# A change to a kernel

A Trainium2 kernel in raw Bass. Each change is traced through the code before it is run; then its result is given, and at the end why.

## The inputs

From the reference program:

~~~python
D_MODEL = 1024
BATCH = 1
SEQ = 1024
DEPTH = 1
MIX_WIDTH = D_MODEL
HG_HEADS = 4
HG_DK = 128
HG_DV = 128
HG_KEY_WIDTH = HG_HEADS * HG_DK
HG_VAL_WIDTH = HG_HEADS * HG_DV
HG_CHUNK = 64
ATT_HEADS = 8
ATT_KV_HEADS = 2
ATT_GROUP = ATT_HEADS // ATT_KV_HEADS
ATT_HD = 64
ATT_Q_WIDTH = ATT_HEADS * ATT_HD
ATT_KV_WIDTH = ATT_KV_HEADS * ATT_HD
WINDOW = 128
ATT_BLOCK = 128
HG_COLS = 2 * HG_KEY_WIDTH + 2 * HG_VAL_WIDTH
ATT_COLS = ATT_Q_WIDTH + 2 * ATT_KV_WIDTH
IN_COLS = HG_COLS + ATT_COLS
D_FF = 2816
CONV_W = 3
EPS = 1e-6
POOL_WINDOWS = (2, 4, 8, 16)
N_POOL_GROUPS = len(POOL_WINDOWS)
POOL_GROUP_DIM = D_MODEL // 8
POOL_W = N_POOL_GROUPS * POOL_GROUP_DIM
FOX_HEADS = 8
FOX_HEAD_DIM = 64
FOX_W = FOX_HEADS * FOX_HEAD_DIM
Q_BLOCK = 128
OFF_POOL = 0
OFF_Q = OFF_POOL + POOL_W
OFF_K = OFF_Q + FOX_W
OFF_V = OFF_K + FOX_W
OFF_F = OFF_V + FOX_W
OFF_GP = OFF_F + FOX_HEADS
OFF_GF = OFF_GP + D_MODEL
IN_W = OFF_GF + D_MODEL
N_MEM = 256
X_HEADS = 4
def setup_inputs(seed=0):
    out = dict(first_inputs(seed))
    for name, value in second_inputs(seed + 1).items():
        if name != "x":
            out[name + "_2"] = value
    return out
def setup_inputs(seed=0):
    import zlib
    import numpy as np
    out = dict(_drawn_inputs(seed))
    spreads = {}
    factors = {'b_attn': 3.208,
     'hg_norm_w': 4.715,
     'sinks': 8.0,
     'norm_ffn_w': 3.562,
     'conv_b': 4.933,
     'conv_b_2': 8.0}
    for name, (base, spread) in spreads.items():
        noise = np.random.default_rng([zlib.crc32(name.encode()), seed]).standard_normal(out[name].shape)
        drawn = base * np.exp(spread * noise) if base else spread * noise
        out[name] = __import__('jax').numpy.asarray(drawn.astype(out[name].dtype))
    for name, factor in factors.items():
        out[name] = (out[name] * factor).astype(out[name].dtype)
    return out
~~~

## The kernel

This version passes the check below. Parts that the changes do not touch are left out, as marked.

~~~python
from contextlib import ExitStack
import concourse.bass as bass
from concourse import mybir
F32 = mybir.dt.float32
F32R = mybir.dt.float32r
BF16 = mybir.dt.bfloat16
I32 = mybir.dt.int32
U8 = mybir.dt.uint8
ALU = mybir.AluOpType
ACT = mybir.ActivationFunctionType
AX = mybir.AxisListType
P = 128
T = 1024
D = 1024
KT = D // P
HALF = 512
# ... lines 17 to 19 left out
NBLK = T // P
# ... lines 21 to 23 left out
HG = 4
LEVELS = 7
# ... lines 26 to 34 left out
PCOL = {}
for _t, _rows in enumerate(PARAM_ROWS):
    _at = 0
    for _name, _n in _rows:
# ... lines 39 to 44 stand in the diff
        return w.rearrange("o (k p) n -> p (o k) n", p=P)
    w_in, w_out, w_gate, w_up = (tiles(a[n]) for n in ("w_in", "w_out", "w_gate", "w_up"))
    w_in2, w_up2 = (tiles(a[n]) for n in ("w_in_2", "w_up_2"))
    w_pool, w_fox, w_mix = (tiles(a[n]) for n in ("w_pool_br_2", "w_fox_br_2", "w_mix_out_2"))
    w_xq, w_xkv, w_xo = (tiles(a[n]) for n in ("w_xq_2", "w_xkv_2", "w_xo_2"))
    def cols(w, base, step, n=CH):
        return lambda i: w[:, :, bass.ds(i * step + base, n)]
# ... lines 52 to 83 left out
        for slot, _ in chunks:
            used[slot] += iters
    return out
def program(nc, a, out):
# ... lines 88 to 101 left out
    with ExitStack() as ctx:
        def sb(name, shape, dt=F32):
            return ctx.enter_context(nc.sbuf_tensor(name, shape, dt))
        def sem(name):
            return ctx.enter_context(nc.semaphore(name))
        def dram(name, shape):
            return nc.dram_tensor(name, shape, F32, kind="Internal").ap()
        def two_names(name, shape):
            at = (nc.sbuf_base + 31) // 32 * 32
            t = sb(name, shape, F32R)
# ... lines 112 to 115 left out
        raw = [sb(f"raw{s}", [P, 2048]) for s in range(2)]
# ... lines 117 to 119 left out
        wl = tuple(WL[:, s * 2048:(s + 1) * 2048] for s in range(3))
        wh2f, wl2f = WHf[:, 2 * 2048:3 * 2048], WLf[:, 2 * 2048:3 * 2048]
        SC = sb("SC", [P, 6144])
# ... lines 123 to 129 stand in the diff
        lvl = sb("lvl", [P, LEVELS, P], U8)
        small = sb("small", [P, 104])
        natural = sb("natural", [P, 32])
# ... lines 133 to 141 left out
        PS = ctx.enter_context(nc.psum_tensor("PS", [P, 8, HALF], F32))
        def pair(n):
            return PS[:, 2 * n:2 * n + 2, :].rearrange("p b n -> p (b n)")
        def sc(at, n):
            return SC[:, at:at + n]
        def half(h):
            return slice(h * HALF, (h + 1) * HALF)
        def pc(name, j=0):
            t, at, _ = PCOL[name]
# ... lines 151 to 157 left out
        v1 = dram("v1", (T, 512))
# ... lines 159 to 165 left out
        mv = dram("mv", (MEM, 512))
        act_rows = dram("act_rows", (DFF, T))
        raw_loaded = [sem(f"raw_loaded{s}") for s in range(3)]
# ... lines 169 to 175 stand in the diff
        passed = {e.engine: sem(f"passed_{n}") for n, e in (("act", nc.scalar), ("dve", nc.vector), ("pool", nc.gpsimd), ("sp", nc.sync))}
        shared = {}
        class Count:
            def __init__(self, semaphore, base):
                self.sem, self.base = semaphore, base
            def __call__(self, value):
                return self.sem, self.base + value
        def counter(name, total):
            if name not in shared:
                shared[name] = [sem(name), 0]
            semaphore, base = shared[name]
            shared[name][1] += total
            return Count(semaphore, base)
# ... lines 189 to 226 left out
        class Enter(Stage):
# ... lines 228 to 238 left out
            def load(self, sp, q):
                sp.dma_start(XN[:, 2 * q:2 * q + 2, :], a["x"].rearrange("o (b p) n -> p (o b) n", p=P)[:, 2 * q:2 * q + 2, :])\
                  .then_inc(self.x_loaded[q].sem, 16)
            def load_memory(self, sp):
                sp.dma_start(MN, a["mem_2"].rearrange("o (b p) n -> p (o b) n", p=P)).then_inc(mem_loaded.sem, 16)
            def turned(self, h, k):
# ... lines 245 to 259 left out
            def scalar(self, act):
                prow = PR.rearrange("p (t n) -> p t n", t=4)
                act.wait_ge(consts_ready, 1)
                for t, names in enumerate(PARAM_ROWS):
                    for name, n in names:
                        _, at, _ = PCOL[name]
# ... lines 266 to 289 left out
                act.wait_ge(consts_ready, N_CONSTS)
                for h in range(2):
# ... lines 292 to 297 left out
                    for b in (4 * h + 2, 4 * h + 3):
                        act.activation(XN[:, b, :], XN[:, b, :], ACT.Copy, scale=natural[:, 20 + b:21 + b]).then_inc(self.by_act.sem, 1)
# ... lines 300 to 333 left out
            def tensor(self, pe):
                pe.wait_ge(consts_ready, N_CONSTS)
                self.raw_tiles(pe, 0, range(KT))
                pe.wait_ge(*self.prm_loaded(16 * (N_PARAM_DMAS + 2)))
                for t in range(4):
                    pe.transpose(PS[:, 6, t * P:(t + 1) * P], PR[:, t * P:(t + 1) * P], ident[:])
# ... lines 340 to 351 left out
            def vector(self, dve):
                n = [0]
                def done(ins):
                    n[0] += 1
# ... lines 356 to 375 stand in the diff
                    dve.wait_ge(*self.rs(h + 1))
                    for b in (4 * h, 4 * h + 1):
                        dve.tensor_scalar(XN[:, b, :], XN[:, b, :], natural[:, 20 + b:21 + b], None, ALU.mult).then_inc(self.by_dve.sem, 1)
                def low(h):
                    for k in range(KT):
                        dve.wait_ge(*self.hi[h](k + 1))
                        dve.scalar_tensor_tensor(out=UL[:, k, half(h)], in0=PS[:, self.bank(h, k), :], scalar=pc("norm_mix_w", k),
                                                 in1=UH[:, k, half(h)].bitcast(F32), op0=ALU.mult, op1=ALU.subtract).then_inc(self.lo[h].sem, 1)
                raw(0, range(KT))
                dve.wait_ge(*self.p_full(1))
                done(dve.tensor_copy(prm[:].rearrange("p t n -> p (t n)"), PS[:, 6, :]))
# ... lines 387 to 390 left out
                low(0)
# ... lines 392 to 395 left out
                _, at, _ = PCOL["lb_logits"]
# ... lines 397 to 411 left out
        class HalfNorm:
# ... lines 413 to 418 left out
                def s(what, total):
                    return [counter(f"half_{what}{h}", total) for h in range(2)]
# ... lines 421 to 529 left out
            def add(self, dve, h, k):
# ... lines 531 to 572 left out
            def low(self, dve, h, k):
# ... lines 574 to 652 left out
        class FFN(Stage):
            GROUPS = FG - 1
# ... lines 655 to 712 left out
            def halves(self, g):
                return (0, 1) if g < 2 else (1, 0)
# ... lines 715 to 770 left out
            def taps(self, g, f, col0):
                def col(name, base):
                    t, at, _ = PCOL[name]
# ... lines 774 to 888 left out
            def scalar(self, act):
# ... lines 890 to 908 left out
                def gate_tap(g, f):
                    _, _, w2, b = self.taps(g, f, 0)
# ... lines 911 to 917 left out
                def up_taps(g):
                    if not self.second:
                        return
                    for f in self.halves(g):
                        _, _, w2, b = self.taps(g, f, 22)
# ... lines 923 to 1007 left out
            def vector(self, dve):
# ... lines 1009 to 1050 left out
                def gate(g, f):
                    w0, w1, _, _ = self.taps(g, f, 0)
                    older(self.g[f], self.tokens_of(0, f), w0, w1, self.tap, self.at(g, f), self.c1, self.c2)
                def up_conv(g, f):
                    w0, w1, _, _ = self.taps(g, f, 22)
# ... lines 1056 to 1188 left out
            def sync(self, sp):
# ... lines 1190 to 1212 left out
                def load_acts(n):
                    last = 2 * self.GROUPS - 1
# ... lines 1215 to 1267 left out
            def gpsimd(self, pool):
                def units(c):
# ... lines 1270 to 1277 left out
                    def low(j):
# ... lines 1279 to 1292 left out
                def rows(n):
# ... lines 1294 to 1301 left out
                    for j in range(5):
# ... lines 1303 to 1305 left out
                        if j:
                            cols = slice((j - 1) * HALF, j * HALF)
                            pool.wait_ge(*self.rows_hi(4 * n + j))
                            ins = pool.tensor_tensor(wl[slot][:, cols], raw[n % 2][:, cols], wh[slot][:, cols].bitcast(F32), ALU.subtract)
# ... lines 1310 to 1316 left out
        class First(Stage):
# ... lines 1318 to 1333 left out
            def setup(self):
                c = counter
                n = sum(self.parts(what) for what, _, _, _ in self.CHUNKS)
# ... lines 1337 to 1341 left out
                release("in1_fq", 1, self.h_full, 4, 0)
                at = 0
                for what, _, seg, pos in self.CHUNKS:
# ... lines 1345 to 1351 stand in the diff
                self.fk, self.lnf, self.scan = s("fk"), s("lnf"), s("scan")
                self.dd, self.ex, self.mr, self.pl, self.pr = s("dd"), s("ex"), s("mr"), s("pl"), s("pr")
                self.e0, self.q0, self.de, self.ke, self.ee = s("e0"), s("q0"), s("de"), s("ke"), s("ee")
                self.tk, self.kc, self.kv, self.st, self.oo = s("tk"), s("kc"), s("kv"), s("st"), s("oo")
                self.sq, self.ss, self.l2, self.r2, self.n1, self.n2, self.hi, self.lo = (
                    s(x) for x in ("sq", "ss", "l2", "r2", "n1", "n2", "hi", "lo"))
                self.o_stored, self.o_loaded = s("o_stored"), s("o_loaded")
                def x(j):
                    return XTf[:, j * T:(j + 1) * T]
                self.q, self.v, self.b, self.k, self.KE, self.KET, self.o = (x(j) for j in range(7))
                self.E = [x(7), sc(T, T)]
                self.M = [sc(5 * T, T), sc(2 * T, T)]
                self.ST, self.Q0, self.S = sc(0, T), sc(3 * T, T), sc(4 * T, T)
                self.F = self.E[1]
                self.R = self.S
                self.ends = sm[:, 0:NBLK]
                self.g, self.f = aHf[:, 0, :], aHf[:, 1, :]
                self.level = [PS[:, 4, :], PS[:, 5, :]]
# ... lines 1370 to 1377 left out
                self.wK = [self.KE, self.KET]
                self.wV = self.E[0]
                self.vz = aLf[:, 1, :]
# ... lines 1381 to 1386 stand in the diff
                        if h == 0:
                            pe.wait_ge(w_ready[pos], use("in1_fq", pos, 0) + 2)
                        H, L = weights(pos, KT)
# ... lines 1390 to 1395 left out
            def products(self, pe):
                n = 0
                for what, _, seg, pos in self.CHUNKS:
# ... lines 1399 to 1444 left out
            def sums(self, pe, h):
                pe.wait_ge(*self.sq(h + 1))
                pe.wait_ge(*self.kc(h + 1))
                if h == HG - 1:
                    pe.wait_ge(*self.wV_ready(1))
                for x in range(2):
                    mm = pe.matmul(pair(1)[:, half(x)], ones[:], self.o[:, half(x)], start=True, stop=True)
                mm.then_inc(self.ss.sem, 1)
            def head_step(self, pe, h, p):
                def c(t, n):
                    return t[:, n * P:(n + 1) * P]
                if p == 0:
                    pe.wait_ge(*self.fk(h * 2 + 2))
                    pe.wait_ge(*self.q_loaded(h * 16 + 16))
                    if h:
                        pe.wait_ge(*self.kc(h))
                    else:
                        pe.wait_ge(*self.m_lo(KT))
                    for n in range(NBLK):
                        mm = pe.matmul(c(pair(1), n), c(self.k, n), c(self.q, n), start=True, stop=True)
# ... lines 1465 to 1477 stand in the diff
                    self.sums(pe, h - 1)
                if p == 3:
                    pe.wait_ge(*self.ke(h + 1))
                    pe.wait_ge(*(self.l2(h) if h else self.pr(1)))
                    for n in range(NBLK):
                        mm = pe.transpose(c(pair(1), n), c(self.KE, n), ident[:])
# ... lines 1484 to 1490 stand in the diff
                        mm = pe.matmul(c(pair(3), n), c(self.KET, n), c(self.v, n), start=True, stop=True)
                    mm.then_inc(self.kv.sem, 1)
                if p == 8:
                    pe.wait_ge(*self.pr(h * 8 + 8))
                    pe.wait_ge(*self.st(h * 7 + 7))
                    pe.wait_ge(*self.q0(h + 1))
                    for n in range(NBLK):
                        mm = pe.matmul(c(pair(3), n), c(self.v, n), c(self.ST, n), start=True, stop=n == 0)
                        if n:
                            mm = pe.matmul(c(pair(3), n), c(self.S, n), c(self.Q0, n), start=False, stop=True)
                    mm.then_inc(self.oo.sem, 1)
            SPREAD = 3
            def scores_at(self, u):
                return pair(2) if u <= self.SPREAD else pair(2 * (u % 2))
            def window_keys(self, b):
                return (0, 1) if b == 0 else (b - 1, 2)
            def turn_values(self, pe):
                pe.wait_ge(*self.vz_done)
                pe.wait_ge(*self.kc(HG))
                for n in range(NBLK):
                    mm = pe.transpose(pair(1)[:, n * P:(n + 1) * P], self.vz[:, n * P:(n + 1) * P], ident[:])
                mm.then_inc(self.wV_turned.sem, 1)
            def window(self, pe, products):
                def scores(u):
                    g, b = u // 8, u % 8
                    k0, nk = self.window_keys(b)
                    if b == 0:
                        pe.wait_ge(*self.w_loaded[g](64))
                    if u == 0:
                        pe.wait_ge(*self.pr(HG * 8))
# ... lines 1521 to 1526 left out
                    for i in range(4):
                        r, t = i // 2, i % 2
                        rows = slice(r * 64, (r + 1) * 64)
# ... lines 1530 to 1532 left out
                def turn(u):
                    k0, nk = self.window_keys(u % 8)
# ... lines 1535 to 1540 left out
                def values(u):
                    g, b = u // 8, u % 8
                    k0, nk = self.window_keys(b)
# ... lines 1544 to 1580 left out
            def scalar(self, act):
# ... lines 1582 to 1587 left out
                for j, (z, func, scale) in enumerate(((zf1, ACT.Sigmoid, 1.0), (zf1, ACT.Sigmoid, 1.0), (zq1, ACT.Copy, HG_SCALE), (zq1, ACT.Copy, HG_SCALE))):
# ... lines 1589 to 1591 left out
                    act.activation(sc(j * T, T), pair(j), func, scale=scale).then_inc(self.h_done.sem, 1)
                    act.wait_ge(*self.h_done(j + 1))
                    store(j, z[(j % 2) * P:(j % 2 + 1) * P, :], sc(j * T, T), "ffqq"[j] + str(j % 2))
                def evacuations():
                    n, tile = 0, 0
                    for what, i, seg, pos in self.CHUNKS:
                        for part in range(self.parts(what)):
# ... lines 1599 to 1625 left out
                            if what in ("mk", "mv") or not first:
                                act.wait_ge(*self.q_done(n))
                                rows = slice(f * P, (f + 1) * P)
                                vt = v1.rearrange("(t p) n -> p t n", p=P)
                                if what in ("f", "g", "q", "a"):
                                    store(j, {"f": zf1, "g": zg1, "q": zq1, "a": aq1}[what][rows, :], z, what + str(f))
                                elif what == "v":
                                    store(j, vt[:, 2 * part - 2:2 * part + 2, i * CH:(i + 1) * CH], z.rearrange("p (t n) -> p t n", t=4), f"v{i}{part // 2}")
# ... lines 1634 to 1641 left out
                def load(dst, src, loaded, *names):
                    for name in names:
                        act.wait_ge(*stored[name])
                    act.dma_start(dst, src).then_inc(loaded.sem, 16)
# ... lines 1646 to 1653 stand in the diff
                    act.activation(self.E[0], self.F if h else self.E[0], ACT.Ln).then_inc(self.lnf.sem, 1)
                evacuated = evacuations()
                for n in range(self.AHEAD):
                    if n == 1:
                        for k in range(KT):
# ... lines 1659 to 1661 left out
                            act.activation(UM[0][:, k, :], self.memory_tile(k), ACT.Copy, scale=pc("mem_g_2", k)).then_inc(self.m_hi.sem, 1)
                    if n == 2:
                        load(self.KE, zf1[0:P, :], self.f_loaded, "f0")
                        load_rows(self.q, zq1, 0, self.q_loaded, "q")
# ... lines 1666 to 1674 left out
                def squares(h):
# ... lines 1676 to 1678 left out
                    act.activation(self.o, pair(3), ACT.Square).then_inc(self.sq.sem, 1)
                def log_of_sums(h):
                    act.wait_ge(*self.ss(h + 1))
                    act.activation(self.R, pair(1), ACT.Ln, bias=eps, scale=1.0 / P).then_inc(self.l2.sem, 1)
# ... lines 1683 to 1685 left out
                def head_step(h, p):
                    def decay(l):
                        act.wait_ge(*self.dd(h * 14 + 2 * (l + 1)))
                        act.activation(self.E[l % 2], self.E[l % 2], ACT.Exp).then_inc(self.ex.sem, 1)
                    if p == 0:
# ... lines 1691 to 1694 left out
                        act.wait_ge(*self.scan(h * 8 + 8))
                        act.activation(self.ends.rearrange("p (n t) -> p n t", t=1),
                                       self.b.rearrange("p (n t) -> p n t", n=NBLK)[:, :, P - 1:P], ACT.Exp).then_inc(self.e0.sem, 1)
                        act.activation(self.Q0, self.b, ACT.Exp).then_inc(self.e0.sem, 1)
                        act.wait_ge(*self.de(h + 1))
                        act.activation(self.KE, self.KE, ACT.Exp).then_inc(self.ee.sem, 1)
                    if p == 1:
                        decay(1)
                        if h + 1 < HG:
                            act.wait_ge(*self.fk(h * 2 + 2))
                            load_rows(self.f, zf1, h + 1, self.f_loaded, "f")
# ... lines 1706 to 1709 left out
                        decay(2)
                    if p == 3:
                        decay(3)
                    if p == 4:
                        act.wait_ge(*self.tk(h + 1))
                        act.activation(self.KET, pair(1), ACT.Copy).then_inc(self.kc.sem, 1)
                        decay(4)
                    if p == 5:
                        if h:
                            act.wait_ge(*self.n2(h))
                            act.dma_start(o1[(h - 1) * P:h * P, :], self.o).then_inc(self.o_stored.sem, 16)
                        load_rows(self.g, zg1, h, self.g_loaded, "g")
# ... lines 1722 to 1724 left out
                    if p == 7 and h + 1 < HG:
                        act.wait_ge(*self.mr(h * LEVELS + LEVELS))
                        act.wait_ge(*self.q0(h + 1))
                        load_rows(self.q, zq1, h + 1, self.q_loaded, "q")
                    if h == HG - 1:
# ... lines 1730 to 1735 left out
                        if p == 8:
                            act.wait_ge(*self.mr(HG * LEVELS))
# ... lines 1738 to 1740 left out
                            act.activation(self.wV, pair(1), ACT.Copy).then_inc(self.wV_ready.sem, 1)
# ... lines 1742 to 1753 left out
                last = HG - 1
# ... lines 1755 to 1764 left out
                def turned(u):
# ... lines 1766 to 1771 left out
                    act.activation(sc((3 + u % 2) * T, n), pair(1)[:, 0:n], ACT.Copy).then_inc(self.pt_done.sem, 1)
                def high(u):
                    g, b = u // 8, u % 8
                    act.wait_ge(*self.wo_full(u + 1))
                    act.activation(UH[:, 4 + 2 * g:6 + 2 * g, b * P:(b + 1) * P], PS[:, 6 + u % 2, 0:CH].rearrange("p (t n) -> p t n", t=2),
                                   ACT.Copy).then_inc(self.wo_hi.sem, 1)
                for t in range(16 + 4):
# ... lines 1779 to 1784 left out
                    if t in self.HEADS_AT:
                        h = self.HEADS_AT.index(t)
                        act.wait_ge(*self.o_loaded(16))
                        act.activation(UH[:, h, :], ULf[:, h, :], ACT.Copy).then_inc(self.o_hi.sem, 1)
                    if t == 1:
                        root(last)
                    if t == 4:
                        act.wait_ge(*self.n2(HG))
                        act.activation(UH[:, last, :], self.o, ACT.Copy).then_inc(self.hi.sem, 1)
                    if t == 0:
                        log_of_sums(last)
                    if t < self.SPREAD:
                        next(evacuated)
                    if t == self.SPREAD:
                        load_queries(2)
                        load_queries(3)
                        act.wait_ge(*self.o_stored(16 * last))
                        act.dma_start(ULf[:, 0:last, :], o1.rearrange("(k p) t -> p k t", p=P)).then_inc(self.o_loaded.sem, 16)
            def columns(self, what, u):
                return sm[:, what * 8 + (u % 2) * 4:what * 8 + (u % 2) * 4 + 4]
            def vector(self, dve):
                for k in range(KT):
                    dve.wait_ge(*self.m_hi(k + 1))
                    dve.scalar_tensor_tensor(out=UM[1][:, k, :], in0=self.memory_tile(k), scalar=pc("mem_g_2", k), in1=UM[0][:, k, :].bitcast(F32),
                                             op0=ALU.mult, op1=ALU.subtract).then_inc(self.m_lo.sem, 1)
# ... lines 1810 to 1815 stand in the diff
                                             op0=ALU.mult, op1=ALU.mult).then_inc(self.n1.sem, 1)
                def gated(h):
                    dve.wait_ge(*self.n1(h + 1))
                    dve.wait_ge(*self.g_loaded(h * 16 + 16))
                    dve.tensor_tensor(self.o, self.o, self.g, ALU.mult).then_inc(self.n2.sem, 1)
                def head_step(h, p):
                    def exponents(l):
                        m = 64 >> l
                        b0, b1 = halves(self.b, m)
                        e0, e1 = halves(self.E[l % 2], m)
                        ref = b0[:, :, m - 1:m].to_broadcast([P, T // (2 * m), m])
                        if l >= 2:
                            dve.wait_ge(*self.mr(h * LEVELS + (l - 1)))
                        dve.tensor_tensor(e0, ref, b0, ALU.subtract).then_inc(self.dd.sem, 1)
# ... lines 1830 to 1853 stand in the diff
                            dve.wait_ge(*self.mr(h * LEVELS))
# ... lines 1855 to 1861 stand in the diff
                            s = slice(n * P, (n + 1) * P)
                            dve.tensor_tensor_scan(self.b[:, s], ones[:], self.E[0][:, s], 0.0, ALU.mult, ALU.add).then_inc(self.scan.sem, 1)
# ... lines 1864 to 1881 stand in the diff
                        decayed(p - 1)
                    if 2 <= p:
                        placed(p - 2)
                    if p == 2:
                        dve.wait_ge(*self.ee(h + 1))
                        dve.tensor_tensor(self.KE, self.k, self.KE, ALU.mult).then_inc(self.ke.sem, 1)
                        dve.wait_ge(*self.e0(h * 2 + 2))
# ... lines 1889 to 1895 left out
                    if p == 7:
                        dve.wait_ge(*self.kv(h + 1))
                        for n in range(NBLK - 1):
                            s0, s1 = slice(n * P, (n + 1) * P), slice((n + 1) * P, (n + 2) * P)
                            if n == 0:
                                dve.tensor_copy(self.S[:, s1], pair(3)[:, s0]).then_inc(self.st.sem, 1)
                            else:
                                dve.wait_ge(*self.st(h * 7 + n))
                                dve.scalar_tensor_tensor(out=self.S[:, s1], in0=self.S[:, s0], scalar=self.ends[:, n:n + 1],
                                                         in1=pair(3)[:, s0], op0=ALU.mult, op1=ALU.add).then_inc(self.st.sem, 1)
# ... lines 1906 to 1909 left out
                def maximum(u):
# ... lines 1911 to 1929 left out
                    dve.tensor_tensor(pairs(es), pairs(nm), by_parity(psink), ALU.add).then_inc(self.m_ready.sem, 1)
                def divide(u):
# ... lines 1932 to 1934 left out
                    dve.tensor_tensor(den, den, es, ALU.add).then_inc(self.p_ready.sem, 1)
# ... lines 1936 to 1942 left out
                def low(u):
# ... lines 1944 to 1946 left out
                    dve.tensor_tensor(t, PS[:, 6 + u % 2, 0:CH].rearrange("p (t n) -> p t n", t=2),
                                      UH[:, 4 + 2 * g:6 + 2 * g, b * P:(b + 1) * P].bitcast(F32), ALU.subtract).then_inc(self.wo_lo.sem, 1)
                last = HG - 1
                for t in range(16 + 4):
# ... lines 1951 to 1958 left out
                    if t == 5:
                        dve.wait_ge(*self.hi(1))
                        dve.tensor_tensor(UL[:, last, :], self.o, UH[:, last, :].bitcast(F32), ALU.subtract).then_inc(self.lo.sem, 1)
# ... lines 1962 to 1967 left out
        class Second(Stage):
# ... lines 1969 to 2100 left out
            def scores(self, pe, u):
# ... lines 2102 to 2111 left out
                for c in range(0, n, HALF):
                    e = min(c + HALF, n)
                    for r in range(2):
                        rows = slice(r * 64, (r + 1) * 64)
# ... lines 2116 to 2171 left out
            def scalar(self, act):
# ... lines 2173 to 2228 left out
                def turned(u, i):
# ... lines 2230 to 2292 left out
            def load(self, act, j):
                s = j % 2
                act.dma_start(self.Q[s], zqk[j * P:(j + 1) * P, :]).then_inc(self.loaded[s].sem, 16)
                act.dma_start(self.K[s], zqk[(4 + j) * P:(5 + j) * P, :]).then_inc(self.loaded[s].sem, 16)
                for r in range(2):
                    act.dma_start(self.bias[s][r], fnc[2 * j + r, :].partition_broadcast(P)).then_inc(self.loaded[s].sem, 16)
            def vector(self, dve):
# ... lines 2300 to 2312 left out
                def done(ins):
                    n[0] += 1
                    ins.then_inc(self.pool_steps.sem, 1)
                    dve.wait_ge(*self.pool_steps(n[0]))
# ... lines 2317 to 2332 left out
                def turned(u, i):
# ... lines 2334 to 2372 left out
        class Branches(Stage):
# ... lines 2374 to 2378 left out
                def s(what, n):
                    return self.count(what, n)
# ... lines 2381 to 2410 left out
            def load(self, act, n):
                i, pos, f = n // 8, n // 4 % 2, n % 4
                if n >= 4:
                    act.wait_ge(*(self.free(n - 3) if (n - 4) // 4 % 2 == 0 else self.used((n - 4) // 8 * 4 + f + 1)))
                if n == 0:
                    act.wait_ge(*self.second.o_full(32))
                    for j in range(2):
                        act.wait_ge(*self.second.zst[j](16 * 18))
                act.dma_start(sc(f * T, T), zgate[i * HALF + pos * D + f * P:i * HALF + pos * D + (f + 1) * P, :]).then_inc(self.loaded[f].sem, 16)
# ... lines 2420 to 2441 left out
            def vector(self, dve):
                second = self.second
                def low(k):
# ... lines 2445 to 2462 left out
        class Chain(Stage):
# ... lines 2464 to 2648 left out
            def scalar(self, act):
# ... lines 2650 to 2685 left out
                def turned(g):
# ... lines 2687 to 2748 left out
            def vector(self, dve):
# ... lines 2750 to 2782 left out
                def turned(g):
# ... lines 2784 to 2787 left out
                def low(g):
# ... lines 2789 to 2854 left out
        class Closing:
# ... lines 2856 to 2904 left out
            def finish(self, dve, b):
                dve.wait_ge(*self.rstd_ready(b + 1))
                dve.wait_ge(*self.ffn.y_free(2 * b + 2))
                if b == 0:
                    dve.wait_ge(*self.turned_act(NBLK))
                    dve.wait_ge(*self.turned_dve(NBLK))
                r = (UHf, ULf)[b // 4][:, 2 * (b % 4):2 * (b % 4) + 2, half(0)]
                x = XT[:, b, :].rearrange("p (a n) -> p a n", a=2)
                for i in ((0, 1) if b == 7 else (slice(0, 2),)):
                    dve.scalar_tensor_tensor(out=x[:, i], in0=x[:, i], scalar=natural[:, 16 + b:17 + b], in1=r[:, i], op0=ALU.mult, op1=ALU.add)\
                       .then_inc(self.done.sem, 1)
            def store(self, sp):
                for b in range(NBLK):
                    for i, at in enumerate((half(0), half(1)) if b == 7 else (slice(0, T),)):
                        sp.wait_ge(*self.done(b + i + 1))
                        sp.dma_start(out[b * P:(b + 1) * P, at], XT[:, b, at]).then_inc(self.st[(b + i) % 4].sem, 16)
                for j in range(4):
                    sp.wait_ge(*self.st[j](48 if j == 0 else 32))
# ... lines 2923 to 2941 left out
        def _(sp):
# ... lines 2943 to 2970 left out
        def _(pool):
            n = 0
            def const(ins):
                ins.then_inc(consts_ready, 1)
            prow = ULf[:, 7, half(1)]
            const(pool.memset(prow, 0.0))
            for s in range(3):
                pool.sem_inc(w_ready[s], 1)
            const(pool.memset(ident[:], 0.0))
            const(pool.memset(ones[:], 1.0))
            const(pool.memset(bmask[:].rearrange("p a n -> p (a n)"), 0.0))
            const(pool.memset(eps, EPS))
# ... lines 2983 to 2991 stand in the diff
                                     pattern=[[1, P]], channel_multiplier=-1))
            const(pool.affine_select(out=bmask[:, 1, :], in_=bmask[:, 1, :], compare_op=ALU.is_ge, fill=NEG, base=0,
# ... lines 2994 to 2999 stand in the diff
                    for pos, (slot, src) in enumerate(chunks):
                        ap = src(i)
# ... lines 3002 to 3011 left out
                        for j in range(5):
# ... lines 3013 to 3015 left out
                            if j:
                                cols = slice((j - 1) * n, j * n)
                                pool.wait_ge(hi_done[slot], u * 4 + j)
                                low = pool.tensor_tensor(wl[slot][:, cols], raw[slot % 2][:, cols], wh[slot][:, cols].bitcast(F32), ALU.subtract)
                        low.then_inc(w_ready[slot], 1)
# ... lines 3021 to 3037 left out
        def _(pe):
            run(pe, "tensor", pe_stage)
        @block.scalar
        def _(act):
            run(act, "scalar", act_stage)
        @block.vector
        def _(dve):
# ... lines 3045 to 3059 left out
~~~

## The check

Each version is built for the chip and then run in the instruction-level simulator with its race detector on. The run must end, and the outputs must be finite and agree with the reference within bounds. A version can fail by a data race, a semaphore race, a deadlock, NaN or inf, wrong values, a read of memory that it has not written, or a refusal by the build. The simulator fills memory that was never written with NaN and refuses most reads of bytes that still belong to an earlier tile.

## Change 1, to the kernel above

~~~diff
--- before.py
+++ after.py
@@ -39,6 +39,7 @@
         PCOL[_name] = (_t, _at, _n)
         _at += _n
 N_CONSTS = 28
+N_MASK_STEPS = 3
 N_PARAM_DMAS = sum(len(r) for r in PARAM_ROWS)
 def weight_segments(a):
     def tiles(w):
@@ -123,7 +124,8 @@
         aH, aHf = two_names("aH", [P, 2, T])
         aL, aLf = two_names("aL", [P, 2, T])
         prm = sb("prm", [P, 4, P])
-        ident = sb("ident", [P, P])
+        both_ident = sb("both_ident", [P, 2 * P])
+        ident, turned_ident = both_ident[:, 0:P], both_ident[:, P:2 * P]
         ones = sb("ones", [P, P])
         bmask = sb("bmask", [P, 3, P], BF16)
         identb = sb("identb", [P, P], BF16)
@@ -169,7 +171,7 @@
         hi_done = [sem(f"hi_done{s}") for s in range(3)]
         w_ready = [sem(f"w_ready{s}") for s in range(3)]
         pe_stage, act_stage, dve_stage = sem("pe_stage"), sem("act_stage"), sem("dve_stage")
-        consts_ready = sem("consts_ready")
+        consts_ready, masks_ready = sem("consts_ready"), sem("masks_ready")
         released = {}
         def release(seg, pos, counter, first, each):
             released[seg, pos] = (counter, first, each)
@@ -356,20 +358,10 @@
                     ins.then_inc(self.v.sem, 1)
                     dve.wait_ge(*self.v(n[0]))
                 dve.wait_ge(consts_ready, N_CONSTS)
-                at = aLf[:, 1, :]
-                si, ti, xi = (at[:, j * P:(j + 1) * P].bitcast(I32) for j in range(3))
-                xf, tri, lm = (at[:, j * P:(j + 1) * P] for j in range(3, 6))
-                done(dve.tensor_tensor(xi, si, ti, ALU.bitwise_xor))
-                done(dve.tensor_copy(xf, xi))
-                done(dve.tensor_tensor(tri, ti, si, ALU.is_gt))
-                done(dve.tensor_tensor(xf, xf, tri, ALU.mult))
-                for l in range(LEVELS):
-                    m = float(1 << l)
-                    done(dve.tensor_scalar(tri, xf, m, None, ALU.is_ge))
-                    done(dve.scalar_tensor_tensor(out=lm, in0=xf, scalar=2 * m, in1=tri, op0=ALU.is_lt, op1=ALU.mult))
-                    done(dve.tensor_copy(lvl[:, l, :], lm))
                 def raw(h, ks):
                     for k in ks:
+                        if h == 1 and k == 0:
+                            dve.wait_ge(masks_ready, N_MASK_STEPS + 1)
                         dve.wait_ge(*self.raw_full(KT * h + k + 1))
                         dve.tensor_copy(self.turned(h, k), PS[:, self.raw_bank(h, k), :]).then_inc(self.raw_done.sem, 1)
                 def scale(h):
@@ -1345,7 +1337,7 @@
                     at += self.parts(what)
                     release(seg, pos, self.q_full, at, 0)
                 self.m_full, self.m_hi, self.m_lo = c("half_acc1", KT), c("half_hi0", KT), c("half_lo0", KT)
-                per_head = {"f_loaded": 16, "q_loaded": 16, "v_loaded": 16, "g_loaded": 16, "fk": 2, "scan": 8, "dd": 14, "ex": 7, "mr": 7, "pl": 8, "pr": 8, "e0": 2}
+                per_head = {"f_loaded": 16, "q_loaded": 16, "v_loaded": 32, "g_loaded": 16, "fk": 2, "scan": 8, "dd": 14, "ex": 7, "mr": 7, "pl": 8, "pr": 8, "e0": 2}
                 def s(what):
                     return c("hgrn_" + what, HG * per_head.get(what, 1))
                 self.f_loaded, self.q_loaded, self.v_loaded, self.g_loaded = s("f_loaded"), s("q_loaded"), s("v_loaded"), s("g_loaded")
@@ -1381,6 +1373,10 @@
                 self.vz_done = self.q_done(36)
                 self.wP = [self.E[1], self.M[1], self.ST]
                 self.wPT = [[sc((3 + j) * T + i * HALF, HALF) for i in range(2)] for j in range(2)]
+            def lower(self, l):
+                return self.M[l % 2][:, 0:HALF]
+            def upper(self, l):
+                return self.M[l % 2][:, HALF:T]
             def first_tiles(self, pe):
                 for h in range(2):
                     for pos in range(2):
@@ -1465,13 +1461,11 @@
                     mm.then_inc(self.pl.sem, 1)
                 if 1 <= p <= LEVELS:
                     l = p - 1
-                    m = 64 >> l
                     pe.wait_ge(*self.mr(h * LEVELS + (l + 1)))
                     if l >= 2:
                         pe.wait_ge(*self.pr(h * 8 + l))
-                    for n in range(NBLK):
-                        upper = c(self.M[l % 2], n).rearrange("p (g h m) -> p g h m", h=2, m=m)[:, :, 1, :]
-                        mm = pe.matmul(self.level[l % 2][:, n * 64:(n + 1) * 64], c(self.M[l % 2], n), upper, start=True, stop=True)
+                    for i in range(NBLK // 2):
+                        mm = pe.matmul(c(self.level[l % 2], i), c(self.lower(l), i), c(self.upper(l), i), start=True, stop=True)
                     mm.then_inc(self.pl.sem, 1)
                 if p == 1 and h:
                     pe.wait_ge(*self.pr(h * 8 + 1))
@@ -1484,7 +1478,7 @@
                     mm.then_inc(self.tk.sem, 1)
                 if p == 4:
                     pe.wait_ge(*self.kc(h + 1))
-                    pe.wait_ge(*self.v_loaded(h * 16 + 16))
+                    pe.wait_ge(*self.v_loaded(h * 32 + 32))
                     if h:
                         pe.wait_ge(*self.n1(h))
                     for n in range(NBLK):
@@ -1646,8 +1640,10 @@
                 def load_rows(dst, src, h, loaded, what):
                     load(dst, src[h * P:(h + 1) * P, :], loaded, what + str(h))
                 def load_values(h):
-                    load(self.v.rearrange("p (c n) -> p c n", c=NBLK), v1.rearrange("(c p) n -> p c n", p=P)[:, :, h * P:(h + 1) * P],
-                         self.v_loaded, f"v{h // 2}0", f"v{h // 2}1")
+                    for turned in range(2):
+                        rows = v1.rearrange("(c a p) n -> a p c n", a=2, p=P)[turned, :, :, h * P:(h + 1) * P]
+                        load(self.v.rearrange("p (c a n) -> p c a n", a=2, n=P)[:, :, turned, :], rows,
+                             self.v_loaded, f"v{h // 2}0", f"v{h // 2}1")
                 def logarithm(h):
                     act.wait_ge(*self.fk(h * 2 + 1))
                     act.wait_ge(*(self.mr(h * LEVELS) if h else self.fk(2)))
@@ -1810,6 +1806,10 @@
                 def halves(t, m):
                     v = t.rearrange("p (n h m) -> p n h m", h=2, m=m)
                     return v[:, :, 0, :], v[:, :, 1, :]
+                def evens(t):
+                    return t.rearrange("p (n t) -> p n t", n=NBLK)[:, 0::2, :]
+                def odds(t):
+                    return t.rearrange("p (n t) -> p n t", n=NBLK)[:, 1::2, :]
                 def normed(h):
                     dve.wait_ge(*self.r2(h + 1))
                     dve.scalar_tensor_tensor(out=self.o, in0=pair(3), scalar=pc("hg_norm_w"), in1=self.R,
@@ -1830,24 +1830,25 @@
                         dve.tensor_tensor(e1, b1, ref, ALU.subtract).then_inc(self.dd.sem, 1)
                     def decayed(l):
                         m = 64 >> l
-                        e0, e1 = halves(self.E[l % 2], m)
-                        m0, m1 = halves(self.M[l % 2], m)
-                        k0, _ = halves(self.k, m)
+                        _, e1 = halves(self.E[l % 2], m)
                         _, q1 = halves(self.q, m)
+                        k, e0 = (t.rearrange("p (i a g h m) -> p i a g h m", a=2, h=2, m=m, i=NBLK // 2) for t in (self.k, self.E[l % 2]))
+                        low = self.lower(l).rearrange("p (i g h m) -> p i g h m", h=2, m=m, i=NBLK // 2)
                         dve.wait_ge(*self.ex(h * LEVELS + (l + 1)))
                         if l >= 2:
                             dve.wait_ge(*self.pl(h * 8 + l))
-                        dve.tensor_tensor(m0, k0, e0, ALU.mult)
-                        dve.tensor_tensor(m1, q1, e1, ALU.mult).then_inc(self.mr.sem, 1)
+                        dve.tensor_tensor(low[:, :, :, 0, :], k[:, :, 0, :, 0, :], e0[:, :, 0, :, 0, :], ALU.mult)
+                        dve.tensor_tensor(low[:, :, :, 1, :], k[:, :, 1, :, 1, :], e0[:, :, 1, ::-1, 0, ::-1], ALU.mult)
+                        dve.tensor_tensor(self.upper(l).rearrange("p (n m) -> p n m", m=m), q1, e1, ALU.mult).then_inc(self.mr.sem, 1)
                     def placed(l):
                         m = 64 >> l
-                        g = P // (2 * m)
+                        n, g = NBLK // 2, P // m
                         dve.wait_ge(*self.pl(h * 8 + (l + 2)))
                         dve.wait_ge(*self.pr(h * 8 + (l + 1)))
-                        mask = lvl[:, 6 - l:7 - l, :].rearrange("p o (g h m) -> p o g h m", h=2, m=m)[:, :, :, 1, :]
-                        st = self.ST.rearrange("p (n g h m) -> p n g h m", n=NBLK, h=2, m=m)[:, :, :, 1, :]
-                        dve.copy_predicated(st, mask.to_broadcast([P, NBLK, g, m]),
-                                            self.level[l % 2].rearrange("p (n g m) -> p n g m", n=NBLK, m=m)).then_inc(self.pr.sem, 1)
+                        mask = lvl[:, l, 0:g].rearrange("p (o g z) -> p o g z", o=1, z=1)
+                        st = self.ST.rearrange("p (n g h m) -> p n g h m", n=n, h=2, m=m)[:, :, :, 1, :]
+                        dve.copy_predicated(st, mask.to_broadcast([P, n, g, m]),
+                                            self.level[l % 2].rearrange("p (n g m) -> p n g m", n=n, m=m)).then_inc(self.pr.sem, 1)
                     if p == 0:
                         dve.wait_ge(*self.f_loaded(h * 16 + 16))
                         if h:
@@ -1855,7 +1856,8 @@
                         F = self.F if h else self.E[0]
                         dve.tensor_scalar(F, self.f if h else self.KE, omlb[:, h:h + 1], lb[:, h:h + 1], ALU.mult, ALU.add).then_inc(self.fk.sem, 1)
                         dve.wait_ge(*self.fk(h * 2 + 1))
-                        dve.tensor_scalar(self.k, F, -1.0, 1.0, ALU.mult, ALU.add).then_inc(self.fk.sem, 1)
+                        dve.tensor_scalar(evens(self.k), evens(F), -1.0, 1.0, ALU.mult, ALU.add)
+                        dve.tensor_scalar(odds(self.k), odds(F)[:, :, ::-1], -1.0, 1.0, ALU.mult, ALU.add).then_inc(self.fk.sem, 1)
                         dve.wait_ge(*self.fk(h * 2 + 2))
                         dve.wait_ge(*self.lnf(h + 1))
                         for n in range(NBLK):
@@ -1864,18 +1866,19 @@
                         dve.wait_ge(*self.scan(h * 8 + 8))
                         exponents(0)
                         bc = self.b.rearrange("p (n t) -> p n t", n=NBLK)
-                        dve.tensor_tensor(self.KE.rearrange("p (n t) -> p n t", n=NBLK),
-                                          bc[:, :, P - 1:P].to_broadcast([P, NBLK, P]), bc, ALU.subtract).then_inc(self.de.sem, 1)
+                        last = bc[:, :, P - 1:P].to_broadcast([P, NBLK, P])
+                        dve.tensor_tensor(evens(self.KE), last[:, 0::2], evens(self.b), ALU.subtract)
+                        dve.tensor_tensor(odds(self.KE), last[:, 1::2], odds(self.b)[:, :, ::-1], ALU.subtract).then_inc(self.de.sem, 1)
                         if h == 0:
-                            dve.wait_ge(*self.v_loaded(16))
+                            dve.wait_ge(*self.v_loaded(32))
                         exponents(1)
                     if p == 1:
                         dve.wait_ge(*self.pl(h * 8 + 1))
                         if h:
                             dve.wait_ge(*self.oo(h))
-                        dve.tensor_tensor(self.ST.rearrange("p (n t) -> p n t", n=NBLK),
-                                          pair(1).rearrange("p (n t) -> p n t", n=NBLK),
-                                          ident[:].rearrange("p (o t) -> p o t", o=1).to_broadcast([P, NBLK, P]), ALU.mult).then_inc(self.pr.sem, 1)
+                        n = NBLK // 2
+                        dve.tensor_tensor(self.ST.rearrange("p (n t) -> p n t", n=n), pair(1).rearrange("p (n t) -> p n t", n=n),
+                                          both_ident[:].rearrange("p (o t) -> p o t", o=1).to_broadcast([P, n, 2 * P]), ALU.mult).then_inc(self.pr.sem, 1)
                         if h == 0:
                             dve.wait_ge(*self.q_loaded(16))
                     if 1 <= p <= LEVELS:
@@ -2983,9 +2986,10 @@
             const(pool.memset(eps_squared, EPS * EPS))
             for t in range(16):
                 const(pool.memset(invt[:, t:t + 1], 1.0 / (t + 1)))
-            const(pool.iota(aLf[:, 1, 0:P].bitcast(I32), pattern=[[0, P]], base=0, channel_multiplier=1))
-            const(pool.iota(aLf[:, 1, P:2 * P].bitcast(I32), pattern=[[1, P]], base=0, channel_multiplier=0))
-            pool.wait_ge(consts_ready, 23)
+            const(pool.memset(turned_ident, 0.0))
+            pool.wait_ge(consts_ready, 22)
+            const(pool.affine_select(out=turned_ident, in_=turned_ident, compare_op=ALU.not_equal, fill=1.0, base=1 - P,
+                                     pattern=[[1, P]], channel_multiplier=1))
             const(pool.affine_select(out=ident[:], in_=ident[:], compare_op=ALU.not_equal, fill=1.0, base=0,
                                      pattern=[[-1, P]], channel_multiplier=1))
             const(pool.affine_select(out=bmask[:, 0, :], in_=bmask[:, 0, :], compare_op=ALU.is_gt, fill=NEG, base=0,
@@ -2994,6 +2998,21 @@
                                      pattern=[[-1, P]], channel_multiplier=1))
             pool.wait_ge(consts_ready, 26)
             const(pool.tensor_copy(identb[:], ident[:]))
+            masks = aLf[:, 1, 0:LEVELS * P]
+            pool.memset(masks, 1.0).then_inc(masks_ready, 1)
+            pool.wait_ge(masks_ready, 1)
+            for last in range(2):
+                for l in range(LEVELS):
+                    m, g = 64 >> l, 1 << l
+                    for turned in range(2):
+                        at = masks[:, l * P + turned * g:l * P + (turned + 1) * g]
+                        sign = -1 if last else 1
+                        row = pool.affine_select(out=at, in_=at, compare_op=ALU.is_ge, fill=0.0,
+                                                 base=sign * (P - 1) * turned + (m - 1) * last, pattern=[[-2 * m * sign, g]],
+                                                 channel_multiplier=sign * (1 - 2 * turned))
+                row.then_inc(masks_ready, 1)
+                pool.wait_ge(masks_ready, last + 2)
+            pool.tensor_copy(lvl[:].rearrange("p l n -> p (l n)"), masks).then_inc(masks_ready, 1)
             held = {}
             for seg, (iters, chunks) in segments.items():
                 def body(i, first=False):
~~~

### Trace

1. The hunks in order.
- `N_MASK_STEPS = 3` is added and `N_CONSTS` stays 28.
- `ident` becomes the left half of `both_ident`, with `turned_ident` on the right.
- Semaphore `masks_ready` is added.
- The DVE build of `lvl` is removed, and a wait is put before turning (1, 0).
- `v_loaded` goes from 16 to 32 per head.
- `lower` and `upper` split `M[l % 2]` at column 512.
- The PE level matmuls go from 8 of 64 columns to 4 of 128, in banks 4 and 5.
- The PE wait on `v_loaded` is rescaled.
- `load_values` becomes two DMAs.
- `evens` and `odds` are added.
- `decayed`, `placed`, `k`, `KE`, the `ST` seed and one DVE wait are rewritten.
- On Pool, two iotas go, `turned_ident` comes, and masks are built in `aLf[:, 1, 0:896]` and copied to `lvl`.

2. Constants count. prow, ident, ones, bmask and eps make 5; `eps_squared` makes 6; sixteen `invt` make 22. The new memset is 23, the turned select 24, ident 25, bmask 26 and 27, identb 28. This equals `N_CONSTS`. `pool.wait_ge(consts_ready, 26)` covers ident at 25.

3. `pool.wait_ge(consts_ready, 22)` stands between the memset of `turned_ident`, number 23, and the `affine_select` that reads it. Is that an unordered read? The wait does not cover number 23. The Trainium skill's GPSIMD page says a core starts instruction N+1 after finishing its own share of N, and that the hazard is reading partitions another core wrote. Both instructions here use the same partitions, so each core reads only what it wrote. A stricter race detector could still object, and other places in this kernel do wait. This remains a risk rather than a demonstrated fault.

4. `turned_ident` contents: base 1 - P = -127, multiplier +1, pattern +1. The value is p + j - 127, zero on the anti-diagonal, so 1.0 goes there. The seed product over four pairs of 256 columns takes the diagonal for even blocks and the anti-diagonal for odd ones, which suits key rows reversed in odd blocks.

5. `masks_ready`: the memset gives 1, the last select of each pass gives 2 and 3, and the copy gives 4. DVE waits `N_MASK_STEPS + 1` = 4. Pool waits only on its own earlier steps, so no cycle arises there. The removed block's own `done` waits disappear with their counts; `done` takes its number from `n[0]`, so later calls stay consistent. Scratch `aLf[:, 1, :]` is kept for Pool until the wait ahead of (1, 0). The exact buffer returned by `turned` is in left-out lines.

6. Mask values. At l = 0, m = 64, g = 1. Even: r >= 0 and 63 - r >= 0 keep rows 0 to 63. Odd, `turned` = 1: 127 - r >= 0, then -127 + 63 + r >= 0, keep rows 64 to 127. At l = 3, m = 8, g = 8, j = 2: even keeps 32 to 39, odd keeps 127 - r in 32 to 39. At l = 6, m = 1, g = 64: the two halves fill all 128 columns. All are right for natural keys in even blocks and reversed keys in odd blocks.

7. `decayed`: at l = 0, `low` is [128, 4, 1, 2, 64]. h = 0 takes even-block keys 0 to 63. h = 1 takes stored positions 64 to 127 of the odd block, natural keys 63 down to 0. `e0[:, :, 1, ::-1, 0, ::-1]` reverses both group and offset to match. At l = 3 the group reversal maps stored group 0 to natural group 7, and at l = 6 m = 1. `upper` receives 8 × 64 = 512 columns. The two unsignalled products precede the signalled one on DVE and write disjoint columns.

8. PE and `placed`: `c(self.lower(l), i)` and `c(self.upper(l), i)` are [128, 128], four outputs filling 512 fp32, one bank. Output rows are stored key positions; columns 0:64 belong to block 2i and 64:128 to 2i+1. `placed` uses n = 4, g = P // m: at l = 0, 4 × 2 × 2 × 64 = 1024 for `ST` and 4 × 2 × 64 = 512 for `level`. At l = 6 they are 4 × 128 × 2 and 4 × 128. Shapes and order agree. The waits on `pl`, `pr` and `mr` retain their values.

9. `self.k` and `KE`: `odds(F)[:, :, ::-1]` and `odds(self.b)[:, :, ::-1]` reverse time within odd blocks. The final increments of `fk` and `de` sit on the later instruction of each pair. `self.ke` multiplies two tensors in the same order. `self.b`, `q` and `Q0` stay natural.

10. `v_loaded`: two DMAs each add 16, and PE waits `h * 32 + 32`, the full sum for the head. DVE's first wait is 32. Thus neither wait can pass on partial completion of the first head's pair.

11. Do the values follow the reversed keys? `KET` is the transpose of `KE`, so in odd block n its partition r holds natural key 127 - r. `pe.matmul(c(pair(3), n), c(self.KET, n), c(self.v, n), ...)` contracts over partitions, so `v` needs row 127 - r at partition r. The score product `c(self.v, n), c(self.ST, n)` contracts over the same key rows and needs the same order.

12. `load_values` forms `v1.rearrange("(c a p) n -> a p c n", a=2, p=P)[turned, :, :, ...]`. For `turned` = 1, c = 0, partition p reads row 128 + p. There is no `::-1` on p. The destination view `[:, :, turned, :]` selects columns 128:256, 384:512 and so on, with partitions straight.
Could `v1` be stored reversed? Its store uses `vt = v1.rearrange("(t p) n -> p t n", p=P)` and the diff leaves it as it was, when the old load read straight rows beside straight keys. So `v` is natural in all eight blocks.

13. Effect at block 1, partition 0: `ST` holds scores of natural key 127 (row 255), while `v` holds row 128. Query 0 of that block should use only key 0; its diagonal score is in stored row 127 and multiplies `v` of row 255, a future token. The state product pairs keys and values wrongly too, and blocks 2 to 7 carry that state. All four odd blocks of all four heads suffer. Numbers stay finite, since every score and value is an ordinary one, and `normed` rescales without restoring the direction.

14. Ranking: the straight `v` rows in odd blocks are certain on every schedule and change a whole mixer branch for most tokens. The wait of 22 is earlier in time, but per-core order covers its operand. Masks, level tiles and counts hold. The forecast is a run that ends with finite outputs that disagree with the reference.

Verdict before the run: it gives wrong values (chance of passing: 3 in 100).

### Result

The version failed with a data race.

~~~text
RaceCondition: Single-core race (core 0)
READ(both_ident) without proper synchronization with prior op WRITE(both_ident) which is Pool instruction #27, but this READ is only synchronized with Pool instructions through #26.
Prior Instruction I-774 :  PL Memset out=[dt.float32@both_ident_set+128:[[256, 128], [1, 128]]] mode=Const constant=0  update:S[consts_ready]++1
Current Instruction I-776 :  PL TensorScalarAffineSelect out=[dt.float32@both_ident_set+128:[[256, 128], [1, 128]]] in=[R[Pool_val_1065353216_777], dt.float32@both_ident_set+128:[[256, 128], [1, 128]]] base=-127 pattern=[[1, 128]] channel_multiplier=1 compare_op=AluOpType.not_equal fill_value=nan  update:S[consts_ready]++1
~~~

## Trying a fix

The message says that I-776, the select over `turned_ident`, reads `both_ident` columns 128 to 255, written by memset I-774, Pool instruction #27, while it is synchronized only through #26. By the counts, five memsets, `eps_squared` and sixteen `invt` give 22 and the new memset gives 23, but `pool.wait_ge(consts_ready, 22)`, set by the change, stops one short. Step 3 saw the gap and dismissed it on core order. The repair must count the memset: 23, directly before its reader. The later mask passes already wait on 1, 2 and 3. The same patch mends what steps 11 to 13 found: in `load_values`, odd blocks keep `v` rows straight against reversed keys. Reversing the DRAM source partition axis there serves both `KET` and `ST`.

~~~diff
--- before.py
+++ after.py
@@ -1642,5 +1642,5 @@
                 def load_values(h):
                     for turned in range(2):
-                        rows = v1.rearrange("(c a p) n -> a p c n", a=2, p=P)[turned, :, :, h * P:(h + 1) * P]
+                        rows = v1.rearrange("(c a p) n -> a p c n", a=2, p=P)[turned, ::1 - 2 * turned, :, h * P:(h + 1) * P]
                         load(self.v.rearrange("p (c a n) -> p c a n", a=2, n=P)[:, :, turned, :], rows,
                              self.v_loaded, f"v{h // 2}0", f"v{h // 2}1")
@@ -2988,5 +2988,5 @@
                 const(pool.memset(invt[:, t:t + 1], 1.0 / (t + 1)))
             const(pool.memset(turned_ident, 0.0))
-            pool.wait_ge(consts_ready, 22)
+            pool.wait_ge(consts_ready, 23)
             const(pool.affine_select(out=turned_ident, in_=turned_ident, compare_op=ALU.not_equal, fill=1.0, base=1 - P,
                                      pattern=[[1, P]], channel_multiplier=1))
~~~

The wait of 23 is reached by Pool's own earlier steps, so it orders the memset without a cycle. With `turned` = 1 the source slice steps by -1, so partition p reads row 127 - p of each odd block, matching `KET` and `ST`. The new risks are a refusal of a negative DRAM step in a DMA, and a race in left-out lines around `aLf` or `v_loaded` that the early stop hid. Passing is likelier than not. Chance of passing: 77 in 100.

The patched version was refused by the build.

~~~text
ValueError: I-17896: neuron-cc cannot compile the DMA traced at kernel.py:1639. Its source access pattern on v1 is [[-512, 128], [131072, 4], [1, 128]] ([step, count] in elements, after Bass reshaped it to match the other side), starting at element 130560. Dim 0 has a step of -512, and only a later dim may step backwards through DRAM. Issue one DMA for each step of dim 0, or copy in forward order and reorder afterwards (a matmul with a flipped identity reverses the partitions of finite values).
  line 3077, in kernel: r = run_bass_kernel_spmd(nc, [arrays], core_ids=[0])
~~~

### A second try, on top of the first

The run shows nothing against the wait of 23: the build refused the patch before any simulation. It was the first try's own slice that fell short. The message says the `v1` source pattern [[-512, 128], [131072, 4], [1, 128]] starts at 130560, row 255, and steps backwards in dim 0, where only a later dim may. An SBUF destination forces the 128 partitions into dim 0, so no single `dma_start` like this one can reverse them. The odd blocks still need reversed rows, by steps 11 to 13. A repair can reverse elsewhere: a copy from DRAM to DRAM can put the four blocks in dim 0 and the reversed rows in dim 1, and a forward load then reads the copy once it has landed. This needs neither PSUM nor another engine, unlike the flipped identity.

~~~diff
--- before.py
+++ after.py
@@ -159,4 +159,5 @@
         ak1 = dram("ak1", (128, T))
         v1 = dram("v1", (T, 512))
+        v1_turned = dram("v1_turned", (HALF, 512))
         o1 = dram("o1", (3 * P, T))
         zqk = dram("zqk", (1024, T))
@@ -1338,5 +1339,5 @@
                     release(seg, pos, self.q_full, at, 0)
                 self.m_full, self.m_hi, self.m_lo = c("half_acc1", KT), c("half_hi0", KT), c("half_lo0", KT)
-                per_head = {"f_loaded": 16, "q_loaded": 16, "v_loaded": 32, "g_loaded": 16, "fk": 2, "scan": 8, "dd": 14, "ex": 7, "mr": 7, "pl": 8, "pr": 8, "e0": 2}
+                per_head = {"f_loaded": 16, "q_loaded": 16, "v_loaded": 48, "g_loaded": 16, "fk": 2, "scan": 8, "dd": 14, "ex": 7, "mr": 7, "pl": 8, "pr": 8, "e0": 2}
                 def s(what):
                     return c("hgrn_" + what, HG * per_head.get(what, 1))
@@ -1479,5 +1480,5 @@
                 if p == 4:
                     pe.wait_ge(*self.kc(h + 1))
-                    pe.wait_ge(*self.v_loaded(h * 32 + 32))
+                    pe.wait_ge(*self.v_loaded(h * 48 + 48))
                     if h:
                         pe.wait_ge(*self.n1(h))
@@ -1641,8 +1642,12 @@
                     load(dst, src[h * P:(h + 1) * P, :], loaded, what + str(h))
                 def load_values(h):
-                    for turned in range(2):
-                        rows = v1.rearrange("(c a p) n -> a p c n", a=2, p=P)[turned, ::1 - 2 * turned, :, h * P:(h + 1) * P]
-                        load(self.v.rearrange("p (c a n) -> p c a n", a=2, n=P)[:, :, turned, :], rows,
-                             self.v_loaded, f"v{h // 2}0", f"v{h // 2}1")
+                    at = slice(h * P, (h + 1) * P)
+                    load(v1_turned.rearrange("(c p) n -> c p n", p=P)[:, :, at],
+                         v1.rearrange("(c a p) n -> a c p n", a=2, p=P)[1, :, ::-1, at],
+                         self.v_loaded, f"v{h // 2}0", f"v{h // 2}1")
+                    act.wait_ge(*self.v_loaded(h * 48 + 16))
+                    blocks = self.v.rearrange("p (c a n) -> p c a n", a=2, n=P)
+                    load(blocks[:, :, 0, :], v1.rearrange("(c a p) n -> a p c n", a=2, p=P)[0, :, :, at], self.v_loaded)
+                    load(blocks[:, :, 1, :], v1_turned.rearrange("(c p) n -> p c n", p=P)[:, :, at], self.v_loaded)
                 def logarithm(h):
                     act.wait_ge(*self.fk(h * 2 + 1))
@@ -1871,5 +1876,5 @@
                         dve.tensor_tensor(odds(self.KE), last[:, 1::2], odds(self.b)[:, :, ::-1], ALU.subtract).then_inc(self.de.sem, 1)
                         if h == 0:
-                            dve.wait_ge(*self.v_loaded(32))
+                            dve.wait_ge(*self.v_loaded(48))
                         exponents(1)
                     if p == 1:
~~~

The copy's source becomes [[131072, 4], [-512, 128], [1, 128]], backwards only in dim 1. ACT waits for its 16 before either load starts, so those increments follow the wait, and PE and DVE wait for all 48. Each head writes its own columns of `v1_turned`, and no semaphore is added. The remaining risks are a left-out wait that still counts `v_loaded` the old way, a refusal of a copy within DRAM, and a race that the early stops hid. Chance of passing: 77 in 100.

The patched version passed the check.

The run confirms the two repairs together: the wait of 23 orders the memset before its reader, and the `v` rows of odd blocks now match the reversed keys. No run tested either alone, and the patched version was not run on a chip. It cures both faults and keeps the merged level products. ScalarE now waits in `load_values` for each head's copy before either load starts, and the patch adds the tensor `v1_turned`. The lines that call `load_values` are left out, so the order of these loads against other uses of `self.v` rests on the run.

## Why change 1 failed

The deciding rule comes from the first message: for the checker, program order on Pool does not order a read after a write, so a wait or an explicit drain has to cover the write. In the kernel before the change the wait was 23, and no select read anything later than the first 22 constants.

The second fault has its own rule: a product that contracts over key rows needs both operands in one row order. The build adds that a DMA may step backwards through DRAM only in a later dim.

On a chip (not run), both operands cover 128 partitions from the same start, so each core reads only what it wrote. The Trainium skill's GPSIMD Engine Reference describes the hazard as a read of partitions that a different core wrote. By that page harm is unlikely, and only the checker objects here.

The trace in hindsight. Step 3 found the exact place and counted it correctly, then played it down with "each core reads only what it wrote". That argument concerns the chip. The step noted that "A stricter race detector could still object", but it left the gap as "a risk rather than a demonstrated fault". The printed code showed the likely answer: `pool.wait_ge(masks_ready, 1)` stands between a Pool memset and selects on the same bytes, and `pool.wait_ge(consts_ready, 26)` stands before the copy from `ident`.

Step 14 repeated the error with "per-core order covers its operand". It also ranked wrong values first, although the race lies earlier, in the Pool prologue, and stops the run there.

Steps 11 to 13 named a second fault, unreversed `v` rows beside reversed keys. The code supports it, but no run showed wrong values, because the race ended the first run and the build refused the first patch. The patched version passed with the rows reversed by a copy from DRAM to DRAM.

To carry over. When a constant is added before a hand-counted semaphore wait on Pool, number the producer of each operand that is read between that wait and the next one, and require the wait's value to reach it unless an earlier wait or an explicit drain already covers it. Judge the race detector's demand separately from what per-core order gives on the chip.
